# A change to a kernel

A Trainium2 kernel in Tile for eight cores. Each change is traced through the code before it is run; then its result is given, and at the end why.

## The inputs

From the reference program:

~~~python
D_MODEL = 2048
BATCH = 1
SEQ = 256
DEPTH = 1
ATTN_WIDTH = D_MODEL // 2
ATTN_HEAD_DIM = 128
N_ATTN_HEADS = ATTN_WIDTH // ATTN_HEAD_DIM
SSM_WIDTH = D_MODEL - ATTN_WIDTH
SSM_HEAD_DIM = 64
N_SSM_HEADS = SSM_WIDTH // SSM_HEAD_DIM
N_SSM_GROUPS = 2
SSM_HEADS_PER_GROUP = N_SSM_HEADS // N_SSM_GROUPS
D_STATE = 128
SSM_CONV = 4
SSM_CHUNK = 256
SSM_CONV_CH = SSM_WIDTH + 2 * N_SSM_GROUPS * D_STATE
MOBA_BLOCK = 256
MOBA_TOPK = 3
MOBA_Q_CHUNK = 32
REL_BUCKETS = 32
REL_MAX_DIST = 128
FFN_DIM = 5632
FFN_CONV = 3
IN_COLS = 3 * ATTN_WIDTH + 2 * SSM_WIDTH + 2 * N_SSM_GROUPS * D_STATE + N_SSM_HEADS
EPS = 1e-6
kernel_name = 'hymba_moba_ssd_convffn_adaln'
_drawn_inputs = setup_float32
def setup_float32(seed: int = 0) -> dict:
    key = jax.random.key(0)
    ks = jax.random.split(key, 24)
    f32 = jnp.float32
    nrm = lambda k, shape, sc: jax.random.normal(k, shape, f32) * sc
    dt0 = jnp.exp(jax.random.uniform(ks[10], (DEPTH, N_SSM_HEADS), f32)
                  * (math.log(0.1) - math.log(0.001)) + math.log(0.001))
    return {
        'x': nrm(ks[0], (BATCH, SEQ, D_MODEL), 1.0),
        'c': nrm(ks[1], (BATCH, D_MODEL), 1.0),
        'w_ada': nrm(ks[2], (DEPTH, D_MODEL, 6 * D_MODEL), 0.5 * D_MODEL ** -0.5),
        'b_ada': nrm(ks[3], (DEPTH, 6 * D_MODEL), 0.01),
        'norm_mix_g': 1.0 + nrm(ks[4], (DEPTH, D_MODEL), 0.05),
        'w_in': nrm(ks[5], (DEPTH, D_MODEL, IN_COLS), D_MODEL ** -0.5),
        'rel_bias': nrm(ks[6], (REL_BUCKETS, N_ATTN_HEADS), 0.2),
        'attn_norm_g': 1.0 + nrm(ks[7], (DEPTH, ATTN_WIDTH), 0.05),
        'conv_ssm_w': nrm(ks[8], (DEPTH, SSM_CONV, SSM_CONV_CH), SSM_CONV ** -0.5),
        'conv_ssm_b': nrm(ks[9], (DEPTH, SSM_CONV_CH), 0.01),
        'dt_bias': dt0 + jnp.log(-jnp.expm1(-dt0)),
        'a_log': jnp.log(jax.random.uniform(ks[11], (DEPTH, N_SSM_HEADS), f32, 1.0, 16.0)),
        'd_skip': 1.0 + nrm(ks[12], (DEPTH, N_SSM_HEADS), 0.1),
        'ssm_norm_g': 1.0 + nrm(ks[13], (DEPTH, SSM_WIDTH), 0.05),
        'w_out': nrm(ks[14], (DEPTH, ATTN_WIDTH + SSM_WIDTH, D_MODEL), (ATTN_WIDTH + SSM_WIDTH) ** -0.5),
        'norm_ffn_g': 1.0 + nrm(ks[15], (DEPTH, D_MODEL), 0.05),
        'w_up': nrm(ks[16], (DEPTH, D_MODEL, 2 * FFN_DIM), D_MODEL ** -0.5),
        'conv_ffn_w': nrm(ks[17], (DEPTH, FFN_CONV, 2 * FFN_DIM), FFN_CONV ** -0.5),
        'conv_ffn_b': nrm(ks[18], (DEPTH, 2 * FFN_DIM), 0.01),
        'w_down': nrm(ks[19], (DEPTH, FFN_DIM, D_MODEL), FFN_DIM ** -0.5),
        'final_norm_g': 1.0 + nrm(ks[20], (D_MODEL,), 0.05),
    }
def setup_float32(seed=0):
    import zlib
    import numpy as np
    out = dict(_drawn_inputs(seed))
    spreads = {}
    factors = {'b_ada': 3.818,
     'norm_mix_g': 3.261,
     'rel_bias': 2.914,
     'attn_norm_g': 5.412,
     'conv_ssm_b': 21.467,
     'd_skip': 111.785,
     'ssm_norm_g': 4.974,
     'norm_ffn_g': 3.674,
     'conv_ffn_b': 8.0}
    for name, (base, spread) in spreads.items():
        noise = np.random.default_rng([zlib.crc32(name.encode()), seed]).standard_normal(out[name].shape)
        drawn = base * np.exp(spread * noise) if base else spread * noise
        out[name] = __import__('jax').numpy.asarray(drawn.astype(out[name].dtype))
    for name, factor in factors.items():
        out[name] = (out[name] * factor).astype(out[name].dtype)
    return out
def setup_inputs():
    return {k: jnp.asarray(v).astype(jnp.bfloat16) for k, v in setup_float32(0).items()}
~~~

## The kernel

This version passes the check below.

~~~python
import math
import ml_dtypes
import numpy as np
import concourse.bass as bass
from concourse import mybir
BF = mybir.dt.bfloat16
F32 = mybir.dt.float32
AF = mybir.ActivationFunctionType
OP = mybir.AluOpType
AX = mybir.AxisListType
ET = mybir.EngineType
NEG = -1.0e30
EPS = 1e-6
D = 2048
S = 256
KT = 16
FF = 5632
FS = 704
GROUPS = [list(range(8))]
def input_shard_spec():
    c8 = ("core_a", "core_b", "hbm")
    c4 = ("core_b", "hbm")
    return {
        "norm_mix_g": (None, c8),
        "rel_bias": (None, c4),
        "attn_norm_g": (None, c4),
        "ssm_norm_g": (None, c4),
        "dt_bias": (None, c4),
        "a_log": (None, c4),
        "d_skip": (None, c4),
        "w_out": (None, None, c8),
        "norm_ffn_g": (None, c8),
        "w_down": (None, None, c8),
        "final_norm_g": (c8,),
    }
def _const_tables():
    i = np.arange(128)
    ident = np.eye(128, dtype=np.float32)
    flip = np.ascontiguousarray(ident[::-1])
    ones = np.ones((128, 128), np.float32)
    upper = (i[:, None] <= i[None, :]).astype(np.float32)
    big = np.concatenate([ident, flip, upper, ones, upper], axis=1)
    hot = np.zeros((33, 384), np.float32)
    m = np.arange(383)
    dist = 255 - m
    n = np.maximum(dist, 0)
    nf = np.maximum(n, 16).astype(np.float32)
    large = 16 + (np.log(nf / np.float32(16)) / np.float32(math.log(128 / 16)) * np.float32(16)).astype(np.int32)
    large = np.minimum(large, 31)
    bucket = np.where(n < 16, n, large)
    for j in range(383):
        if dist[j] >= 0:
            hot[bucket[j], j] = 1.0
        else:
            hot[32, j] = NEG
    selm = np.zeros((8, 4 * 128), np.float32)
    selm[0:4, 0:128] = 1.0 / 1024
    selm[4:6, 128:256] = 1.0 / 512
    selm[6:8, 256:384] = 1.0 / 512
    selm[:, 384:512] = 1.0 / 2048
    b = ml_dtypes.bfloat16
    return big.astype(b), hot.astype(b), selm.astype(b)
def kernel(tc, ins, outs):
    nc = tc.nc
    big_np, hot_np, sel_np = _const_tables()
    big_d = nc.inline_tensor(big_np, name="k_big")
    hot_d = nc.inline_tensor(hot_np, name="k_hot")
    sel_d = nc.inline_tensor(sel_np, name="k_sel")
    u_d = nc.dram_tensor("u_scratch", [2, 384], BF)
    x, c = ins["x"], ins["c"]
    w_ada, w_in, w_up = ins["w_ada"], ins["w_in"], ins["w_up"]
    w_out, w_down = ins["w_out"], ins["w_down"]
    pid = nc.partition_id()
    sync_dep = mybir.DependencyInfo(mybir.DependencyClass.Sync, mybir.DependencyReason.DATA)
    with (
        tc.sbuf_pool(name="sb", bufs=1) as sb,
        tc.psum_pool(name="ps", bufs=6) as psp,
        tc.psum_pool(name="acc", bufs=1) as accp,
    ):
        cnt = [0]
        def T(shape, dt=BF, name=None, tag=None, **kw):
            cnt[0] += 1
            nm = name or f"t{cnt[0]}"
            return sb.tile(shape, dt, name=nm, tag=tag or nm, **kw)
        def PS(dt=F32, name=None):
            cnt[0] += 1
            return psp.tile([128, 512 if dt == F32 else 1024], dt, name=name or f"p{cnt[0]}", tag="bank")
        dn = [accp.tile([128, 512], F32, name=f"dn{i}") for i in range(2)]
        def busy(n):
            for _ in range(n):
                nc.tensor.matmul(dn[1][:, 0:512], ident, big[:, 0:512], start=True, stop=True)
        def spin(n):
            for _ in range(n):
                nc.tensor.matmul(dn[1][:, 0:1], ident, big[:, 0:1], start=True, stop=True)
        weights = []
        def wload(out, in_, eng=None, depth=4):
            i = (eng or nc.sync).dma_start(out=out, in_=in_)
            if depth and len(weights) >= depth:
                tc.add_manual_dep(i.ins, weights[-depth].ins.name, sync_dep, reason="pace")
            weights.append(i)
            return i
        c_sb = T([16, 128], name="c_sb")
        nc.scalar.dma_start(out=c_sb[:], in_=c[0, :].rearrange("(k p) -> k p", p=128))
        big = T([128, 640], name="big")
        nc.scalar.dma_start(out=big[:], in_=big_d[:, :])
        ident = big[:, 0:128]
        flip = big[:, 128:256]
        upper = big[:, 256:384]
        ones = big[:, 384:512]
        tri_full = big[:, 256:512]
        gmask = big[:, 256:640]
        ada_src = w_ada[0].rearrange("(k p) (n c) -> p k n c", p=128, c=D)
        ada = {}
        def load_ada(kind, depth, parts=range(4), after=None):
            if kind not in ada:
                ada[kind] = T([128, KT, 256], name=f"ada{kind}", tag="ada" if kind != 5 else "H", bufs=3 if kind != 5 else 2)
            t = ada[kind]
            for h in parts:
                i = wload(t[:, 4 * h : 4 * h + 4, :], ada_src[:, 4 * h : 4 * h + 4, kind, bass.ds(pid * 256, 256)], depth=depth)
                if after is not None and h == parts[0]:
                    tc.add_manual_dep(i.ins, after.ins.name, sync_dep, reason="leave the DMA queues to the exchange")
        x_sb = T([128, 2, D], name="x_sb", tag="x0")
        for i in range(2):
            nc.sync.dma_start(out=x_sb[:, i, :], in_=x[0, 128 * i : 128 * i + 128, :])
        load_ada(1, 0)
        rows1 = T([16, 128], name="rows1")
        nc.sync.dma_start(
            out=rows1[0:12, :],
            in_=ins["b_ada"][0].rearrange("(n c) -> n c", c=D)[:, bass.ds(pid * 256, 256)].rearrange("n (i p) -> n i p", p=128),
        )
        nc.sync.dma_start(out=rows1[12:14, :], in_=ins["norm_mix_g"][0].rearrange("(i p) -> i p", p=128))
        nc.sync.dma_start(out=rows1[14:16, :], in_=ins["norm_ffn_g"][0].rearrange("(i p) -> i p", p=128))
        load_ada(0, 0)
        a = pid // 4
        arm_index = {e: 1 - a for e in (ET.PE, ET.Activation, ET.DVE)}
        j4 = pid % 4
        g2 = j4 // 2
        w_in_t = w_in[0].rearrange("(k p) c -> p k c", p=128)
        win = T([128, KT, 768], name="win", tag="A")
        wdt = T([128, KT, 4], name="wdt")
        off = [
            pid * 256 + a * 2048,
            pid * 256 + a * 2048 + 1024,
            nc.s_assert_within((1 - a) * (j4 * 256) + a * (g2 * 128 + 3072) + 2048, 2048, 5248, skip_runtime_bounds_check_because="pid is in range(8)"),
            nc.s_assert_within((1 - a) * (j4 * 256) + a * (g2 * 128 + 3200) + 2176, 2176, 5504, skip_runtime_bounds_check_because="pid is in range(8)"),
        ]
        wid = [256, 256, 128, 128]
        pos = [0, 256, 512, 640]
        def load_win(s_, after=None, parts=range(4)):
            kk = KT // 4
            for h in parts:
                i = wload(
                    win[:, kk * h : kk * h + kk, pos[s_] : pos[s_] + wid[s_]],
                    w_in_t[:, kk * h : kk * h + kk, bass.ds(off[s_], wid[s_])],
                )
                if after is not None and h == parts[0]:
                    tc.add_manual_dep(i.ins, after.ins.name, sync_dep, reason="leave the DMA queues to the exchange")
        load_win(0, parts=range(2))
        hot = T([33, 384], name="hot")
        rel = T([33, 2], name="rel")
        nc.gpsimd.memset(rel[:], 1.0)
        nc.gpsimd.dma_start(out=hot[:], in_=hot_d[:, :])
        nc.gpsimd.dma_start(out=rel[0:32, :], in_=ins["rel_bias"][:, :])
        rows2 = T([24, 128], name="rows2")
        cw = ins["conv_ssm_w"][0]
        cb = ins["conv_ssm_b"]
        nc.gpsimd.dma_start(out=rows2[0:8, :], in_=cw[:, bass.ds(j4 * 256, 256)].rearrange("t (i p) -> t i p", p=128))
        nc.gpsimd.dma_start(out=rows2[8:12, :], in_=cw[:, bass.ds(g2 * 128 + 1024, 128)])
        nc.gpsimd.dma_start(out=rows2[12:16, :], in_=cw[:, bass.ds(g2 * 128 + 1280, 128)])
        nc.gpsimd.dma_start(out=rows2[16:18, :], in_=cb[0:1, bass.ds(j4 * 256, 256)].rearrange("o (i p) -> (o i) p", p=128))
        nc.gpsimd.dma_start(out=rows2[18:19, :], in_=cb[0:1, bass.ds(g2 * 128 + 1024, 128)])
        nc.gpsimd.dma_start(out=rows2[19:20, :], in_=cb[0:1, bass.ds(g2 * 128 + 1280, 128)])
        nc.gpsimd.dma_start(out=rows2[20:22, :], in_=ins["attn_norm_g"][0].rearrange("(i p) -> i p", p=128))
        nc.gpsimd.dma_start(out=rows2[22:24, :], in_=ins["ssm_norm_g"][0].rearrange("(i p) -> i p", p=128))
        hv = T([128, 3, 4], name="hv")
        for i, nm in enumerate(("dt_bias", "a_log", "d_skip")):
            nc.gpsimd.dma_start(out=hv[:, i, :], in_=bass.AP(ins[nm], 0, [[0, 128], [1, 4]]))
        xo = T([128, 2, 256], name="xo")
        nc.gpsimd.dma_start(out=xo[:], in_=x[0].rearrange("(i p) d -> p i d", p=128)[:, :, bass.ds(pid * 256, 256)])
        nc.gpsimd.dma_start(out=wdt[:], in_=w_in_t[:, :, bass.ds(j4 * 4 + 5632, 4)])
        def columns(rows, n, name, dt=F32):
            p = PS(BF)
            nc.tensor.transpose(p[:, 0:n], rows[0:n, :], ident[0:n, 0:n])
            t = T([128, n], dt, name=name)
            nc.vector.tensor_copy(t[:], p[:, 0:n])
            return t
        def mod_dots(kind):
            p = PS()
            for i in range(2):
                for k in range(KT):
                    nc.tensor.matmul(p[:, i : i + 1], ada[kind][:, k, 128 * i : 128 * i + 128], sc[:, k : k + 1], start=(k == 0), stop=(k == KT - 1))
            return p
        def mod_vec(kind):
            p = mod_dots(kind)
            t = T([128, 2], F32, name=f"mod{kind}")
            nc.vector.tensor_tensor(t[:], p[:, 0:2], v1[:, 2 * kind : 2 * kind + 2], op=OP.add)
            return t
        def gather(dst, src, pattern):
            with tc.collective(replica_groups=GROUPS, shared_outs=[dst], sems=1) as cc:
                (recv,) = cc.sems
                inc = cc.remote_dma_broadcast_einops(dst, src, remote_sem=recv, repeat=pattern)
                cc.wait_inc(recv, inc, acquire=[dst])
        mark_t = T([128, 1], F32, name="mark_t")
        def gathers(*triples, marked=None, waits=()):
            mark = None
            with tc.collective(replica_groups=GROUPS, shared_outs=[t[0] for t in triples], sems=len(triples)) as cc:
                incs = []
                waited = 0
                for n, (d, s_, p_) in enumerate(triples):
                    incs.append(cc.remote_dma_broadcast_einops(d, s_, remote_sem=cc.sems[n], repeat=p_, sizes={"q": 4} if "q" in p_ else None))
                    if n == marked:
                        mark = tc.keep_in_program_order(nc.gpsimd.memset(mark_t[:], 0.0))
                    ready = len(triples) if n == len(triples) - 1 else waits[n] if waits else 0
                    for m in range(waited, ready):
                        cc.wait_inc(cc.sems[m], incs[m], acquire=[triples[m][0]])
                    waited = max(waited, ready)
            return mark
        sc = T([128, 16], name="sc")
        ce = T([128, 16], F32, name="ce")
        gs = T([128, 2, 2], F32, name="gs")
        gsa = T([128, 8, 2, 2], F32, name="gsa")
        junk = T([128, D], name="junk", tag="wo")
        ss = T([128, 2], F32, name="ss")
        rs = T([128, 2], F32, name="rs")
        eps_t = T([128, 1], F32, name="eps_t")
        xT = T([128, KT, S], name="xT", tag="H", bufs=2)
        hT = T([128, KT, S], name="hT", tag="H", bufs=2)
        scr = T([128, 8 * 2 * 258], name="scr", tag="E2")
        dg = scr[:, 0:2048].rearrange("p (i c) -> p i c", i=16)
        u_sb = T([2, 384], name="u_sb")
        bias_r = T([128, 2, 256], name="bias_r")
        xoT = T([128, 2, S], name="xoT")
        pad = T([128, 4, 4 + S], name="pad")
        identf = T([128, 128], F32, name="identf")
        with tc.manual_schedule(engines={ET.PE, ET.Activation, ET.DVE, ET.Pool}):
            nc.vector.memset(eps_t[:], EPS)
            nc.gpsimd.memset(pad[:], 0.0)
            nc.gpsimd.tensor_copy(identf[:], ident)
            nc.scalar.preload_act_table_set("natural_log_exp_and_others")
            pc = PS(BF)
            nc.tensor.transpose(pc[:, 0:16], c_sb[:], ident[0:16, 0:16])
            nc.scalar.activation(ce[:], pc[:, 0:16], AF.Exp, scale=-1.0)
            nc.vector.tensor_scalar(ce[:], ce[:], 1.0, None, op0=OP.add)
            nc.vector.reciprocal(ce[:], ce[:])
            nc.vector.tensor_tensor(sc[:], ce[:], pc[:, 0:16], op=OP.mult)
            spin(48)
            busy(12)
            for i in range(2):
                nc.scalar.activation(junk[:], x_sb[:, i, :], AF.Square, accum_out=ss[:, i : i + 1])
                nc.scalar.activation(rs[:, i : i + 1], ss[:, i : i + 1], AF.Ln, bias=eps_t[:], scale=1.0 / D)
                nc.scalar.activation(rs[:, i : i + 1], rs[:, i : i + 1], AF.Exp, scale=-0.5)
                nc.vector.tensor_scalar(x_sb[:, i, :], x_sb[:, i, :], rs[:, i : i + 1], None, op0=OP.mult)
            v1 = columns(rows1, 16, "v1")
            m1 = mod_vec(1)
            nc.vector.scalar_tensor_tensor(gs[:, 0, :], m1[:], 1.0, v1[:, 12:14], op0=OP.add, op1=OP.mult)
            def turn_x(q):
                p = PS(BF)
                for kk in range(4):
                    for i in range(2):
                        k = 4 * q + kk
                        nc.tensor.transpose(p[:, 256 * kk + 128 * i : 256 * kk + 128 * i + 128], x_sb[:, i, 128 * k : 128 * k + 128], ident)
                dst = xT[:, 4 * q : 4 * q + 4, :].rearrange("p k t -> p (k t)")
                if q % 2:
                    nc.vector.tensor_copy(dst, p[:])
                else:
                    nc.scalar.copy(dst, p[:])
            def shift_dots(k0, k1):
                for k in range(k0, k1):
                    for i in range(2):
                        nc.tensor.matmul(p0[i][:, 0:1], ada[0][:, k, 128 * i : 128 * i + 128], sc[:, k : k + 1], start=(k == 0), stop=(k == KT - 1))
            turn_x(0)
            turn_x(1)
            p0 = [PS() for i in range(2)]
            turn_x(2)
            shift_dots(0, 8)
            turn_x(3)
            shift_dots(8, KT)
            for i in range(2):
                gs_done = nc.vector.tensor_tensor(gs[:, 1, i : i + 1], p0[i][:, 0:1], v1[:, i : i + 1], op=OP.add)
            load_win(0, gs_done, parts=(2, 3))
            load_win(2)
            load_win(3)
            load_win(1)
            v2 = columns(rows2, 24, "v2")
            pu = PS()
            nc.tensor.matmul(pu[0:2, 0:384], rel[:], hot[:], start=True, stop=True)
            nc.vector.tensor_copy(u_sb[:], pu[0:2, 0:384])
            gather(gsa[:], gs[:], "R p a b -> S p R a b")
            nc.gpsimd.dma_start(out=u_d[:, :], in_=u_sb[:])
            busy(4)
            for k in range(KT):
                s1 = gsa[:, k // 2, 0, k % 2 : k % 2 + 1]
                s2 = gsa[:, k // 2, 1, k % 2 : k % 2 + 1]
                if k % 3 == 2:
                    nc.scalar.activation(hT[:, k, :], xT[:, k, :], AF.Identity, bias=s2, scale=s1)
                else:
                    nc.vector.tensor_scalar(hT[:, k, :], xT[:, k, :], s1, s2, op0=OP.mult, op1=OP.add)
            for i in range(8):
                nc.gpsimd.tensor_scalar(dg[:, i, :], ident, v2[:, i : i + 1], None, op0=OP.mult)
            nc.gpsimd.dma_start(out=bias_r[:], in_=bass.AP(u_d, 0, [[1, 128], [384, 2], [1, 256]]))
            for i in range(8, 16):
                nc.gpsimd.tensor_scalar(dg[:, i, :], ident, v2[:, i : i + 1], None, op0=OP.mult)
            sel = T([8, 512], name="sel")
            nc.gpsimd.dma_start(out=sel[:], in_=sel_d[:, :])
            rows3 = T([44, 128], name="rows3")
            fw = ins["conv_ffn_w"][0].rearrange("t (g c) -> t g c", c=FF)
            fb = ins["conv_ffn_b"].rearrange("t (g c) -> t g c", c=FF)
            for g in range(2):
                nc.gpsimd.dma_start(out=rows3[15 * g : 15 * g + 15, :], in_=fw[:, g, bass.ds(pid * FS, 640)].rearrange("t (i p) -> t i p", p=128))
                nc.gpsimd.dma_start(out=rows3[33 + 5 * g : 38 + 5 * g, :], in_=fb[0, g : g + 1, bass.ds(pid * FS, 640)].rearrange("o (i p) -> (o i) p", p=128))
            nc.gpsimd.dma_start(out=rows3[30:33, :].rearrange("t (g c) -> t g c", g=2), in_=fw[:, :, bass.ds(pid * FS + 640, 64)])
            nc.gpsimd.dma_start(out=rows3[43:44, :].rearrange("t (g c) -> t g c", g=2), in_=fb[:, :, bass.ds(pid * FS + 640, 64)])
            fin_g = T([128, 256], name="fin_g")
            nc.gpsimd.dma_start(out=fin_g[:], in_=bass.AP(ins["final_norm_g"], 0, [[0, 128], [1, 256]]))
        load_ada(2, 4)
        load_ada(4, 4)
        load_ada(3, 4)
        wo = T([128, KT, 256], name="wo", tag="wo")
        def load_out(h, after=None):
            i = wload(wo[:, 4 * h : 4 * h + 4, :], w_out[0].rearrange("(k p) c -> p k c", p=128)[:, 4 * h : 4 * h + 4, :])
            if after is not None:
                tc.add_manual_dep(i.ins, after.ins.name, sync_dep, reason="leave the DMA queues to the exchange")
        load_out(0)
        load_out(1)
        load_out(2)
        load_out(3)
        wu = T([128, KT, 2, FS], name="wu")
        wu_src = w_up[0].rearrange("(k p) (g c) -> p k g c", p=128, c=FF)
        def load_up(c0, c1, after=None, first=0, parts=range(8)):
            for g in range(2):
                for kq in range(4):
                    if 4 * g + kq not in parts:
                        continue
                    i = wload(wu[:, 4 * kq : 4 * kq + 4, g, c0:c1], wu_src[:, 4 * kq : 4 * kq + 4, g, bass.ds(pid * FS + c0, c1 - c0)])
                    if after is not None and 4 * g + kq == first:
                        tc.add_manual_dep(i.ins, after.ins.name, sync_dep, reason="leave the DMA queues to the exchange")
        pay1 = [T([128, S], name=f"pay1_{h}") for h in range(2)]
        st1 = T([1, 2, S], name="st1")
        def proj(p, c0, w=128, o0=0):
            for k in range(KT):
                nc.tensor.matmul(p[:, o0 : o0 + S], win[:, k, c0 : c0 + w], hT[:, k, :], start=(k == 0), stop=(k == KT - 1))
        def hilo(dst, p):
            nc.scalar.copy(dst[:, 0, :], p)
            return nc.vector.tensor_tensor(dst[:, 1, :], p, dst[:, 0, :], op=OP.subtract)
        mods = {k: T([128, 2], F32, name=f"mod{k}") for k in (2, 3, 4, 5)}
        def mod_add(kind, p):
            nc.vector.tensor_tensor(mods[kind][:], p[:, 0:2], v1[:, 2 * kind : 2 * kind + 2], op=OP.add)
        def turn_xo():
            pxo = PS(BF)
            for dt_ in range(2):
                for i in range(2):
                    nc.tensor.transpose(pxo[:, 256 * dt_ + 128 * i : 256 * dt_ + 128 * i + 128], xo[:, i, 128 * dt_ : 128 * dt_ + 128], ident)
            return pxo
        def copy_xo(pxo):
            nc.vector.tensor_copy(xoT[:].rearrange("p a t -> p (a t)"), pxo[:, 0:512])
        def attn_arm():
            qk = T([128, 4, S], name="qk")
            v_sb = T([128, 2, 256], name="v_sb")
            sq = T([128, 2, S], name="sqa")
            mx = T([128, 4], F32, name="mx")
            sm = T([128, 4], F32, name="sm")
            prs = [T([128, 384], name=f"pr{h}") for h in range(2)]
            pTs = [T([128, 384], name=f"pT{h}") for h in range(2)]
            spans = ((0, 256), (256, 384))
            def qk_proj(m):
                p = PS()
                proj(p, 128 * m)
                if m < 2:
                    nc.scalar.activation(qk[:, m, :], p[:, 0:S], AF.Identity, scale=128.0**-0.5)
                else:
                    nc.vector.tensor_copy(qk[:, m, :], p[:, 0:S])
            def logits(h):
                ps_ = PS()
                nc.tensor.matmul(ps_[:, 0:256], flip, bias_r[:, h, :], start=True, stop=False)
                nc.tensor.matmul(ps_[:, 0:256], qk[:, h, 128:256], qk[:, 2 + h, :], start=False, stop=True)
                nc.tensor.matmul(ps_[:, 256:384], flip, bias_r[:, h, 128:256], start=True, stop=False)
                nc.tensor.matmul(ps_[:, 256:384], qk[:, h, 0:128], qk[:, 2 + h, 0:128], start=False, stop=True)
                for i, (lo, hi) in enumerate(spans):
                    n = 2 * h + i
                    nc.vector.tensor_reduce(mx[:, n : n + 1], ps_[:, lo:hi], axis=AX.X, op=OP.max, negate=True)
                    nc.scalar.activation(prs[h][:, lo:hi], ps_[:, lo:hi], AF.Exp, bias=mx[:, n : n + 1], accum_out=sm[:, n : n + 1])
            def norm(h):
                nc.vector.reciprocal(sm[:, 2 * h : 2 * h + 2], sm[:, 2 * h : 2 * h + 2])
                for i, (lo, hi) in enumerate(spans):
                    nc.vector.tensor_scalar(prs[h][:, lo:hi], prs[h][:, lo:hi], sm[:, 2 * h + i : 2 * h + i + 1], None, op0=OP.mult)
            def vproj(i):
                p = PS()
                for k in range(KT):
                    nc.tensor.matmul(p[:, 0:256], hT[:, k, 128 * i : 128 * i + 128], win[:, k, 512:768], start=(k == 0), stop=(k == KT - 1))
                nc.scalar.copy(v_sb[:, i, :], p[:, 0:256])
            def turn(h):
                pt = PS(BF)
                nc.tensor.transpose(pt[:, 0:128], prs[h][:, 256:384], ident)
                nc.tensor.transpose(pt[:, 128:256], prs[h][:, 0:128], ident)
                nc.tensor.transpose(pt[:, 256:384], prs[h][:, 128:256], ident)
                nc.vector.tensor_copy(pTs[h][:], pt[:, 0:384])
            def pv(h):
                po = PS()
                nc.tensor.matmul(po[:, 0:256], v_sb[:, 0, 128 * h : 128 * h + 128], pTs[h][:, 0:256], start=True, stop=False)
                nc.tensor.matmul(po[:, 128:256], v_sb[:, 1, 128 * h : 128 * h + 128], pTs[h][:, 256:384], start=False, stop=True)
                nc.scalar.activation(sq[:, h, :], po[:, 0:256], AF.Square)
                nc.vector.tensor_scalar(pay1[h][:], po[:, 0:256], v2[:, 20 + h : 21 + h], None, op0=OP.mult)
                nc.tensor.matmul(pstat[0:1, 0:256], ones[:, 0:1], sq[:, h, :], start=(h == 0), stop=(h == 1))
            qk_proj(0)
            qk_proj(1)
            vproj(0)
            vproj(1)
            qk_proj(2)
            logits(0)
            qk_proj(3)
            logits(1)
            norm(0)
            norm(1)
            mod_add(2, mod_dots(2))
            mod_add(4, mod_dots(4))
            pstat = PS()
            turn(0)
            turn(1)
            pv(0)
            pv(1)
            hilo(st1, pstat[0:1, 0:256])
            mod_add(3, mod_dots(3))
            copy_xo(turn_xo())
            busy(14)
            for _ in range(2):
                nc.vector.memset(sm[:, 0:1], 0.0)
        def ssm_arm():
            dsk = T([128, 2], F32, name="dsk")
            ea = T([128, 4], F32, name="ea")
            nc.scalar.activation(ea[:], hv[:, 1, :], AF.Exp)
            vd = T([128, 2, 4], F32, name="vd")
            va = T([128, 2, 4], F32, name="va")
            dtv = T([128, 2, 4], F32, name="dtv")
            adt = T([128, 2, 4], F32, name="adt")
            ah = T([128, 2, 4], name="ah")
            al = T([128, 2, 4], name="al")
            xbc = T([128, 4, S], name="xbc")
            def conv_in(m, c0):
                p = PS()
                proj(p, c0)
                nc.vector.tensor_copy(pad[:, m, 4 : 4 + S], p[:, 0:S])
            def conv(m):
                p2 = PS()
                for t in range(4):
                    nc.tensor.matmul(p2[:, 0:S], dg[:, (2 * t + m if m < 2 else 4 * m + t), :], pad[:, m, 1 + t : 1 + t + S], start=(t == 0), stop=(t == 3))
                nc.scalar.activation(xbc[:, m, :], p2[:, 0:S], AF.Silu, bias=v2[:, 16 + m : 17 + m])
            conv_in(0, 0)
            pd4 = PS()
            for k in range(KT):
                nc.tensor.matmul(pd4[0:4, 0:S], wdt[:, k, :], hT[:, k, :], start=(k == 0), stop=(k == KT - 1))
            d4 = T([4, S], F32, name="d4")
            nc.scalar.copy(d4[:], pd4[0:4, 0:S])
            conv_in(1, 128)
            pd = PS()
            for i in range(2):
                nc.tensor.transpose(pd[:, 4 * i : 4 * i + 4], d4[:, 128 * i : 128 * i + 128], identf[0:4, 0:4])
            for i in range(2):
                nc.vector.tensor_tensor(vd[:, i, :], pd[:, 4 * i : 4 * i + 4], hv[:, 0, :], op=OP.add)
            nc.scalar.activation(va[:], vd[:], AF.Abs)
            nc.scalar.activation(va[:], va[:], AF.Exp, scale=-1.0)
            nc.scalar.activation(va[:], va[:], AF.Ln, bias=1.0)
            for h in range(4):
                nc.vector.tensor_copy(dsk[64 * (h % 2) : 64 * (h % 2) + 64, h // 2 : h // 2 + 1], hv[64 * (h % 2) : 64 * (h % 2) + 64, 2, h : h + 1])
            nc.vector.scalar_tensor_tensor(dtv[:], vd[:], 0.0, va[:], op0=OP.max, op1=OP.add)
            for i in range(2):
                nc.vector.scalar_tensor_tensor(adt[:, i, :], dtv[:, i, :], -1.0, ea[:], op0=OP.mult, op1=OP.mult)
            nc.vector.tensor_copy(ah[:], adt[:])
            nc.vector.tensor_tensor(al[:], adt[:], ah[:], op=OP.subtract)
            ab = scr[:, 2048:4096].rearrange("p (q i h c) -> p q i h c", q=2, i=2, h=4)
            for q_, srcq in enumerate((ah, al)):
                for i in range(2):
                    nc.vector.tensor_copy(ab[:, q_, i], srcq[:, i, :].unsqueeze(2).to_broadcast([128, 4, 128]))
            conv_in(2, 512)
            conv_in(3, 640)
            pa = PS()
            for q_, srcq in enumerate((ah, al)):
                nc.tensor.matmul(pa[:, 0:4], upper, srcq[:, 0, :], start=(q_ == 0), stop=(q_ == 1))
            for q_, srcq in enumerate((ah, al)):
                nc.tensor.matmul(pa[:, 4:8], ones, srcq[:, 0, :], start=(q_ == 0), stop=False)
                nc.tensor.matmul(pa[:, 4:8], upper, srcq[:, 1, :], start=False, stop=(q_ == 1))
            acs = T([128, 8], F32, name="acs")
            nc.vector.tensor_copy(acs[:], pa[:, 0:8])
            Lt = []
            for h in range(4):
                pe_ = PS()
                for q_ in range(2):
                    nc.tensor.matmul(pe_[:, 0:256], ab[:, q_, 0, h, :], tri_full, start=(q_ == 0), stop=False)
                    nc.tensor.matmul(pe_[:, 128:256], ab[:, q_, 1, h, :], upper, start=False, stop=(q_ == 1))
                e = T([128, 384], F32, name=f"le{h}", tag="le", bufs=2)
                nc.vector.tensor_scalar(e[:, 0:256], pe_[:, 0:256], acs[:, h : h + 1], 0.0, op0=OP.subtract, op1=OP.min)
                nc.vector.tensor_scalar(e[:, 256:384], pe_[:, 128:256], acs[:, 4 + h : 5 + h], 0.0, op0=OP.subtract, op1=OP.min)
                L = T([128, 384], name=f"L{h}")
                nc.scalar.activation(L[:], e[:], AF.Exp)
                Lt.append(L)
            conv(0)
            conv(1)
            conv(2)
            conv(3)
            zs = T([128, 2, S], name="zs")
            X = T([128, 2, 4, 64], name="X")
            sq = T([128, 2, S], name="sqs")
            ys = [T([128, S], F32, name=f"y{m}") for m in range(2)]
            pstat = PS()
            def zproj(m):
                p = PS()
                proj(p, 256 + 128 * m)
                nc.scalar.activation(zs[:, m, :], p[:, 0:S], AF.Silu)
            def tokens(m):
                px = PS(BF)
                for i in range(2):
                    nc.tensor.transpose(px[:, 128 * i : 128 * i + 128], xbc[:, m, 128 * i : 128 * i + 128], ident)
                nc.vector.tensor_tensor(
                    X[:, :, 2 * m : 2 * m + 2, :], px[:, 0:256].rearrange("p (i h d) -> p i h d", i=2, h=2),
                    dtv[:, :, 2 * m : 2 * m + 2].unsqueeze(3).to_broadcast([128, 2, 2, 64]), op=OP.mult,
                )
            def mix(m):
                py = PS()
                for hh in range(2):
                    h = 2 * m + hh
                    o = py[64 * hh : 64 * hh + 64, :]
                    nc.tensor.matmul(o[:, 0:256], X[:, 0, h, :], Lt[h][:, 0:256], start=True, stop=False)
                    nc.tensor.matmul(o[:, 128:256], X[:, 1, h, :], Lt[h][:, 256:384], start=False, stop=True)
                nc.vector.scalar_tensor_tensor(ys[m][:], xbc[:, m, :], dsk[:, m : m + 1], py[:, 0:256], op0=OP.mult, op1=OP.add)
            def finish():
                for m in range(2):
                    nc.vector.tensor_tensor(ys[m][:], ys[m][:], zs[:, m, :], op=OP.mult)
                    nc.scalar.activation(sq[:, m, :], ys[m][:], AF.Square)
                for m in range(2):
                    nc.vector.tensor_scalar(pay1[m][:], ys[m][:], v2[:, 22 + m : 23 + m], None, op0=OP.mult)
            def stat(m):
                nc.tensor.matmul(pstat[0:1, 0:256], ones[:, 0:1], sq[:, m, :], start=(m == 0), stop=(m == 1))
            zproj(0)
            tokens(0)
            tokens(1)
            pg = PS()
            nc.tensor.matmul(pg[:, 0:256], xbc[:, 2, 0:128], xbc[:, 3, :], start=True, stop=True)
            nc.tensor.matmul(pg[:, 256:384], xbc[:, 2, 128:256], xbc[:, 3, 128:256], start=True, stop=True)
            G = T([128, 384], name="G")
            nc.vector.tensor_tensor(G[:], pg[:, 0:384], gmask, op=OP.mult)
            for h in range(4):
                nc.vector.tensor_tensor(Lt[h][:], Lt[h][:], G[:], op=OP.mult)
            zproj(1)
            mix(0)
            mix(1)
            finish()
            p2_ = mod_dots(2)
            p4_ = mod_dots(4)
            p3_ = mod_dots(3)
            pxo = turn_xo()
            stat(0)
            stat(1)
            hilo(st1, pstat[0:1, 0:256])
            mod_add(2, p2_)
            mod_add(4, p4_)
            mod_add(3, p3_)
            copy_xo(pxo)
            busy(14)
            nc.scalar.preload_act_table_set("natural_log_exp_and_others")
        with tc.manual_schedule(engines={ET.PE, ET.Activation, ET.DVE}):
            for arm in tc.Switch(arm_index, 2):
                if arm == 1:
                    attn_arm()
                else:
                    ssm_arm()
        ev1 = [T([128, 8, S], name=f"ev1_{h}", tag=f"x{h}") for h in range(2)]
        sv1 = T([8, 2, S], name="sv1")
        sent = gathers(
            (ev1[0][:], pay1[0][:], "R p t -> S p R t"),
            (ev1[1][:], pay1[1][:], "R p t -> S p R t"),
            (sv1[:], st1[:], "R p a t -> S (R p) a t"),
            marked=2,
        )
        mid = tc.manual_schedule(engines={ET.PE, ET.Activation, ET.DVE})
        mid.__enter__()
        gate_m, scale_f, shift_f = mods[2], mods[4], mods[3]
        gsf = T([128, 2], F32, name="gsf")
        nc.vector.scalar_tensor_tensor(gsf[:], scale_f[:], 1.0, v1[:, 14:16], op0=OP.add, op1=OP.mult)
        load_ada(5, 4, range(4), sent)
        load_up(0, 256, parts=range(5))
        xog = T([128, 2, S], F32, name="xog")
        for i in range(2):
            nc.vector.tensor_scalar(xog[:, i, :], xoT[:, i, :], gsf[:, i : i + 1], None, op0=OP.mult)
        def sum_stat(p, n, sv):
            for q_ in range(2):
                nc.tensor.matmul(p, sel[:, 128 * n : 128 * n + 128], sv[:, q_, :], start=(q_ == 0), stop=(q_ == 1))
        def rstd(dst, p):
            nc.scalar.activation(dst, p, AF.Ln, bias=eps_t[:])
            nc.scalar.activation(dst, dst, AF.Exp, scale=-0.5)
        x1 = T([128, 2, S], F32, name="x1")
        pay2 = [T([128, 258], name=f"pay2_{i}") for i in range(2)]
        st2 = T([1, 2, S], name="st2")
        sq2 = T([128, 2, S], name="sq2", tag="sqa")
        for i in range(2):
            nc.vector.tensor_copy(pay2[i][:, 256:258], shift_f[:, i : i + 1].to_broadcast([128, 2]))
        lnv = T([128, 2, S], F32, name="lnv")
        ln0 = T([128, S], F32, name="ln0", tag="v_sb")
        ratio = T([128, 2, S], name="ratio", tag="X")
        R0 = T([128, S], F32, name="R0", tag="bias_r")
        pp = [PS() for i in range(2)]
        def out_mm(r0, r1, i, first, last):
            ks = [(r, h) for h in range(2) for r in range(r0, r1)]
            for q_, (r, h) in enumerate(ks):
                nc.tensor.matmul(
                    pp[i][:, 0:S], wo[:, 2 * r + h, 128 * i : 128 * i + 128], ev1[h][:, r, :],
                    start=(first and q_ == 0), stop=(last and q_ == len(ks) - 1),
                )
        pr0 = PS()
        sum_stat(pr0[:, 0:256], 0, sv1)
        pr1 = PS()
        for g in range(2):
            sum_stat(pr1[:, 256 * g : 256 * g + 256], 1 + g, sv1)
        nc.scalar.activation(ln0[:], pr0[:, 0:256], AF.Ln, bias=eps_t[:])
        for g in range(2):
            nc.scalar.activation(lnv[:, g, :], pr1[:, 256 * g : 256 * g + 256], AF.Ln, bias=eps_t[:])
            nc.vector.tensor_tensor(lnv[:, g, :], lnv[:, g, :], ln0[:], op=OP.subtract)
        for g in range(2):
            nc.scalar.activation(ratio[:, g, :], lnv[:, g, :], AF.Exp, scale=-0.5)
        nc.scalar.activation(R0[:], ln0[:], AF.Exp, scale=-0.5)
        for i in range(2):
            out_mm(0, 4, i, True, False)
        for g in range(2):
            for h in range(2):
                pair = ev1[h][:, 4 + 2 * g : 6 + 2 * g, :]
                nc.vector.tensor_tensor(pair, pair, ratio[:, g : g + 1, :].to_broadcast([128, 2, S]), op=OP.mult)
            for i in range(2):
                out_mm(4 + 2 * g, 6 + 2 * g, i, False, g == 1)
        tm = T([128, 2, S], F32, name="tm", tag="qk")
        for i in range(2):
            x1_near = nc.vector.scalar_tensor_tensor(tm[:, i, :], pp[i][:, 0:S], gate_m[:, i : i + 1], R0[:], op0=OP.mult, op1=OP.mult)
            nc.vector.scalar_tensor_tensor(pay2[i][:, 0:S], tm[:, i, :], gsf[:, i : i + 1], xog[:, i, :], op0=OP.mult, op1=OP.add)
        for i in range(2):
            nc.vector.tensor_tensor(x1[:, i, :], tm[:, i, :], xoT[:, i, :], op=OP.add)
            nc.scalar.activation(sq2[:, i, :], x1[:, i, :], AF.Square)
        v3 = columns(rows3, 44, "v3")
        def tap(t, idx):
            j = 15 * (idx // 5) + 5 * t + idx % 5 if idx < 10 else 30 + t
            return v3[:, j : j + 1]
        wsum = T([128, 11], F32, name="wsum")
        for g0, st_ in ((0, 0), (5, 15)):
            nc.vector.tensor_tensor(wsum[:, g0 : g0 + 5], v3[:, st_ : st_ + 5], v3[:, st_ + 5 : st_ + 10], op=OP.add)
            nc.vector.tensor_tensor(wsum[:, g0 : g0 + 5], wsum[:, g0 : g0 + 5], v3[:, st_ + 10 : st_ + 15], op=OP.add)
        nc.vector.tensor_tensor(wsum[:, 10:11], v3[:, 30:31], v3[:, 31:32], op=OP.add)
        nc.vector.tensor_tensor(wsum[:, 10:11], wsum[:, 10:11], v3[:, 32:33], op=OP.add)
        p5_ = mod_dots(5)
        busy(6)
        pst2 = PS()
        for i in range(2):
            nc.tensor.matmul(pst2[0:1, 0:S], ones[:, 0:1], sq2[:, i, :], start=(i == 0), stop=(i == 1))
        hilo(st2, pst2[0:1, 0:S])
        x1t = T([128, 2, 256], F32, name="x1t", tag="xbc")
        def turn_x1():
            for tt in range(2):
                px1 = PS()
                for i in range(2):
                    nc.tensor.transpose(px1[:, 128 * i : 128 * i + 128], x1[:, i, 128 * tt : 128 * tt + 128], identf[:])
                nc.scalar.copy(x1t[:, tt, :], px1[:, 0:256])
        gfb = T([128, 256], F32, name="gfb", tag="zs")
        gds = [T([128, 128], name=f"gd{g}") for g in range(2)]
        mod_add(5, p5_)
        for g in range(2):
            nc.vector.tensor_scalar(gds[g][:], ident, mods[5][:, g : g + 1], None, op0=OP.mult)
        ev2 = [T([128, 8, 258], name=f"ev2_{i}", tag=f"E{2 + i}") for i in range(2)]
        sv2 = T([8, 2, S], name="sv2")
        sent = gathers(
            (ev2[0][:], pay2[0][:], "R p t -> S p R t"),
            (ev2[1][:], pay2[1][:], "R p t -> S p R t"),
            (sv2[:], st2[:], "R p a t -> S (R p) a t"),
            marked=1,
            waits=(0, 2),
        )
        mid.__exit__(None, None, None)
        load_up(0, 256, sent, 5, parts=range(5, 8))
        load_up(256, 704)
        wd = T([128, 8, 6, 256], name="wd", tag="A")
        wd_src = w_down[0].rearrange("(r f) c -> f r c", r=8)
        for i in range(5):
            for rh in range(2):
                wload(wd[:, 4 * rh : 4 * rh + 4, i, :], wd_src[128 * i : 128 * i + 128, 4 * rh : 4 * rh + 4, :])
        for r in range(8):
            wload(wd[16 * r : 16 * r + 16, 0:4, 5, :], w_down[0, FS * r + 640 : FS * r + 704, :].rearrange("(q p) c -> p q c", q=4))
        Rf = T([128, S], F32, name="Rf")
        wm = T([128, KT, 2, 64], name="wm")
        def up_tile(idx):
            p = PS()
            for q_ in range(KT):
                h, r = q_ // 8, q_ % 8
                k = 2 * r + h
                if idx == 0 and q_ == 8:
                    turn_x1()
                if idx < 5:
                    lhs = wu[:, k, 0, 128 * idx : 128 * idx + 128]
                elif idx < 10:
                    lhs = wu[:, k, 1, 128 * (idx - 5) : 128 * (idx - 5) + 128]
                else:
                    lhs = wm[:, k, :, :].rearrange("p g c -> p (g c)")
                nc.tensor.matmul(p[:, 0:257], lhs, ev2[h][:, r, 0:257], start=(q_ == 0), stop=(q_ == KT - 1))
            return p
        def conv_tile(n, idx, p):
            u = T([128, 4 + S], name=f"u{n}", tag="u", bufs=4)
            nc.vector.tensor_scalar(u[:, 2:4], p[:, 256:257].to_broadcast([128, 2]), -1.0, None, op0=OP.mult)
            bia = T([128, 1], F32, name=f"bia{n}", tag="bia", bufs=4)
            nc.vector.scalar_tensor_tensor(bia[:], p[:, 256:257], wsum[:, idx : idx + 1], v3[:, 33 + idx : 34 + idx], op0=OP.mult, op1=OP.add)
            nc.vector.tensor_tensor(u[:, 4 : 4 + S], p[:, 0:S], Rf[:], op=OP.mult)
            o = T([128, S], name=f"cv{n}", tag="cv", bufs=4)
            if n < 10:
                nc.scalar.activation(o[:], u[:, 4 : 4 + S], AF.Identity, bias=bia[:], scale=tap(2, idx))
            else:
                nc.vector.tensor_scalar(o[:], u[:, 4 : 4 + S], tap(2, idx), bia[:], op0=OP.mult, op1=OP.add)
            nc.vector.scalar_tensor_tensor(o[:], u[:, 3 : 3 + S], tap(1, idx), o[:], op0=OP.mult, op1=OP.add)
            nc.vector.scalar_tensor_tensor(o[:], u[:, 2 : 2 + S], tap(0, idx), o[:], op0=OP.mult, op1=OP.add)
            return o
        evs = {}
        block = []
        n_up = 0
        for j_, i in enumerate(range(6)):
            at = T([128, S], name=f"at{i}", tag=f"L{i}" if i < 4 else None)
            sg = T([128, S], name=f"sg{i}", tag="sg", bufs=2)
            if j_ % 2 == 0:
                evp = T([128, 2, 8, S], name=f"ev3_{j_}", tag="H" if j_ < 4 else "ev3", bufs=2 if j_ < 4 else 1)
            ev = evp[:, j_ % 2]
            if i < 5:
                pg_ = up_tile(i) if i not in (1, 3) else pg_next
                if i == 2:
                    pg_next = up_tile(3)
                pv_ = up_tile(5 + i)
                if i == 0:
                    pg_next = up_tile(1)
                    prf = PS()
                    sum_stat(prf[:, 0:256], 3, sv2)
                    rstd(Rf[:], prf[:, 0:256])
                    tc.keep_in_program_order(nc.scalar.preload_act_table(AF.Silu))
                og = conv_tile(n_up, i, pg_)
                ov = conv_tile(n_up + 1, 5 + i, pv_)
                if i == 1:
                    for g in range(2):
                        tc.keep_in_program_order(nc.scalar.copy(wm[:, :, g, :], wu[:, :, g, 640:704]))
                n_up += 2
                nc.scalar.activation(sg[:], og[:], AF.Silu)
                nc.vector.tensor_tensor(at[:], sg[:], ov[:], op=OP.mult)
            else:
                om = conv_tile(n_up, 10, up_tile(10))
                n_up += 1
                vv = T([64, S], name="vlow")
                nc.vector.tensor_copy(vv[:], om[64:128, :])
                nc.scalar.activation(sg[0:64, :], om[0:64, :], AF.Silu)
                nc.vector.tensor_tensor(at[0:64, :], sg[0:64, :], vv[:], op=OP.mult)
            evs[i] = ev
            if i < 5:
                block.append((ev, at[:], "R p t -> S p R t"))
            else:
                block.append((ev[:, 0:4, :], at[0:64, :], "R (q p) t -> S (R p) q t"))
        with tc.manual_schedule(engines={ET.Pool}):
            gathers(*block, waits=(0, 0, 0, 3, 3))
        tc.keep_in_program_order(nc.scalar.preload_act_table_set("natural_log_exp_and_others"))
        order = (0, 1, 2, 3, 4, 5)
        def down(tt, tiles):
            for i in tiles:
                ev = evs[i]
                n_ = 8 if i < 5 else 4
                for r in range(n_):
                    nc.tensor.matmul(
                        dn[tt][:, 0:256], ev[:, r, 128 * tt : 128 * tt + 128], wd[:, r, i, :],
                        start=(i == 0 and r == 0), stop=(i == order[-1] and r == n_ - 1),
                    )
        with tc.manual_schedule(engines={ET.PE, ET.DVE}):
            down(0, order[:3])
            pgf = PS()
            for g in range(2):
                nc.tensor.matmul(pgf[:, 128 * g : 128 * g + 128], ones, gds[g][:], start=True, stop=True)
            nc.vector.tensor_copy(gfb[:], pgf[:, 0:256])
            down(1, order[:2])
            down(0, order[3:])
            down(1, order[2:])
        ot = T([128, 2, 8, 256], name="ot", tag="wo")
        pay4, ev4, st4, stat4, sf = [], [], [], [], []
        for tt in range(2):
            pay4.append(T([128, 256], name=f"pay4_{tt}"))
            ev4.append(T([128, 8, 256], name=f"ev4_{tt}", tag=f"x{tt}"))
            st4.append(T([128, 8], F32, name=f"st4_{tt}"))
            stat4.append(T([128, 1], F32, name=f"stat4_{tt}"))
            sf.append(T([128, 1], F32, name=f"sf{tt}"))
        def residual(tt):
            jk = T([128, 256], name=f"jk{tt}")
            x2 = T([128, 256], F32, name=f"x2_{tt}", tag=f"y{tt}")
            nc.vector.tensor_tensor(x2[:], dn[tt][:, 0:256], gfb[:], op=OP.mult)
            nc.vector.tensor_tensor(x2[:], x2[:], x1t[:, tt, :], op=OP.add)
            nc.vector.tensor_tensor(pay4[tt][:], x2[:], fin_g[:], op=OP.mult)
            nc.scalar.activation(jk[:], x2[:], AF.Square, accum_out=stat4[tt][:])
        def exchange(tt, spans):
            gathers(
                (st4[tt][:], stat4[tt][:], "R p a -> S p (R a)"),
                *[(ev4[tt][lo:hi], pay4[tt][lo:hi, :], "R p t -> S p R t") for lo, hi in spans],
            )
        def last_rstd(tt):
            nc.vector.tensor_reduce(sf[tt][:], st4[tt][:], axis=AX.X, op=OP.add)
            nc.scalar.activation(sf[tt][:], sf[tt][:], AF.Ln, bias=eps_t[:], scale=1.0 / D)
            nc.scalar.activation(sf[tt][:], sf[tt][:], AF.Exp, scale=-0.5)
        def scale_dve(tt, lo, hi):
            nc.vector.tensor_scalar(ot[lo:hi, tt, 0:6, :], ev4[tt][lo:hi, 0:6, :], sf[tt][lo:hi], None, op0=OP.mult)
        def scale_act(tt, lo, hi):
            nc.scalar.activation(ot[lo:hi, tt, 6:8, :], ev4[tt][lo:hi, 6:8, :], AF.Identity, scale=sf[tt][lo:hi])
        def store(tt, lo, hi):
            nc.sync.dma_start(out=outs[0][0, 128 * tt + lo : 128 * tt + hi, :], in_=ot[lo:hi, tt].rearrange("p r d -> p (r d)"))
        halves = ((0, 64), (64, 128))
        with tc.manual_schedule(engines={ET.DVE, ET.Activation}):
            residual(0)
            exchange(0, ((0, 128),))
            last_rstd(0)
            scale_act(0, 0, 128)
            residual(1)
            scale_dve(0, 0, 128)
            exchange(1, halves)
            store(0, 0, 128)
            last_rstd(1)
            for lo, hi in halves:
                scale_dve(1, lo, hi)
                scale_act(1, lo, hi)
                store(1, lo, hi)
~~~

## The check

Each version is built for the chip and then run in the instruction-level simulator with its race detector on. The run must end, and the outputs must be finite and agree with the reference within bounds. A version can fail by a data race, a semaphore race, a deadlock, NaN or inf, wrong values, a read of memory that it has not written, or a refusal by the build. The simulator fills memory that was never written with NaN and refuses most reads of bytes that still belong to an earlier tile. Tile gives a tile its slot at its first write; tiles of one tag take their slots in the order in which the code first writes them, while other ready work may be reordered; a deadlock over slots is found when the kernel is built. The race detector takes semaphore waits and drains, with what follows from them, as order. Queue order serves between TensorE's matmuls and transposes, except in the row-tile case below; on another engine it does not order a compute instruction's write after an earlier compute instruction's read, whatever the distance. It also counts as data races, when nothing orders them, two engines on one PSUM bank and 32-partition quadrant, reads included; two matmuls from different row tiles of one tiling mode into one bank and quadrant; and two Pool instructions in which different Q7 cores both read or both write the same 16 partitions, the cores being counted from each operand's start partition. A wait on an engine's compute instruction covers its earlier compute instructions. Most reads of SBUF or PSUM bytes last written under another tensor's name are refused, padding included.

## Change 1, to the kernel above

~~~diff
--- before.py
+++ after.py
@@ -733,7 +733,7 @@
                 ov = conv_tile(n_up + 1, 5 + i, pv_)
                 if i == 1:
                     for g in range(2):
-                        tc.keep_in_program_order(nc.scalar.copy(wm[:, :, g, :], wu[:, :, g, 640:704]))
+                        tc.keep_in_program_order(nc.gpsimd.tensor_copy(wm[:, :, g, :], wu[:, :, g, 640:704]))
                 n_up += 2
                 nc.scalar.activation(sg[:], og[:], AF.Silu)
                 nc.vector.tensor_tensor(at[:], sg[:], ov[:], op=OP.mult)
~~~

### Trace

1. The diff has one hunk. At `i == 1` of the up loop, the two copies `wm[:, :, g, :] <- wu[:, :, g, 640:704]` move from the Activation queue to the Pool queue, still wrapped in `tc.keep_in_program_order`. Buffers touched are `wm` [128, 16, 2, 64] bf16 and `wu` [128, 16, 2, 704] bf16, both in SBUF. No tile, tag, PSUM bank or named semaphore changes.

2. Is the operand legal for Pool? Both sides are SBUF, so the Trainium skill's rule that GpSimd has no PSUM access (its PSUM page) is not touched. Each operand takes 128 partitions from dim 0. The source per partition is 16 runs of 64 at step 1408, the destination 16 runs of 64 at step 128, 1024 elements each. Shapes agree: [128, 16, 64] on both sides. The kernel already runs `nc.gpsimd.tensor_copy(identf[:], ident)`, and `keep_in_program_order` already wraps a `nc.gpsimd.memset` in `gathers`. Legal.

3. Are the values the same? Trip g=0 copies columns 640..703 of group 0 to `wm[:, :, 0, :]`; g=1 does group 1. Together they fill 16*2*64 = 2048 elements per partition, the whole tile. A bf16 to bf16 copy through fp32 is exact. `up_tile(10)` reads `wm[:, k, :, :]` for k = 0..15 as [128, 128], all of it written.

4. Who writes `wu[..., 640:704]` first? `load_up(256, 704)` issues eight loads on sync, g 0..1 by kq 0..3, covering columns 256..703. All are traced before the up loop, so each copy depends on four of them, and Tile emits the waits on Pool instead of Activation. The consumer edge is Pool to PE, also tracked from the tile's accesses. Nothing is left unordered by the engine change.

5. Could two Pool instructions clash by Q7 core? Both copies start at partition 0 in source and destination, so core k serves 16k..16k+15 in both. They write different columns of those partitions through the same core. The neighbouring `mark_t` memset also starts at partition 0. The GPSIMD page of the Trainium skill warns only about one core reading what another wrote in the previous Pool instruction; here neither copy reads a Pool compute output.

6. Does the in-order Pool queue close a cycle? Before the copies in program order comes the second exchange, `marked=1, waits=(0, 2)`: sends of `ev2[0]` and `ev2[1]`, the `mark_t` memset, waits for 0 and 1, the `sv2` send, and its wait. The first of the loads `load_up(0, 256, sent, 5, parts=range(5, 8))` needs that memset, and the later loads are paced by four. Chain: memset, load of part 5, the loads of 256..704 paced behind it, copies. If a copy were ahead of the memset on Pool, the queue would block for ever. The edge `tc.add_manual_dep(i.ins, after.ins.name, sync_dep, ...)`, the pacing of `wload` and the RAW edge on `wu` together make the copy a descendant of the memset, so no legal order places it there.

7. And after the copies? `gathers(*block, waits=(0, 0, 0, 3, 3))` sits in a Pool manual schedule, traced after the loop. Its first send needs `at0`, which does not need `wm`; at worst it starts later, behind the copies. The copies need only sync-queue loads, and those loads need earlier weights, the second exchange's memset and `wu`'s own slot. None needs block 3. The `wd` loads in tag `A` come after the `wu` loads and wait for `win` readers in the finished arms. Send 5 needs `at5`, hence `wm`, hence the copies, which precede it on Pool: consistent direction.

8. Across cores: a core whose Pool waits for its own weights delays its peers' receives, yet those weights come from its local inputs and from an exchange already complete in Pool order. No core's copy waits on a peer's third exchange.

9. What did Activation lose? The two copies sat between `conv_tile` activations and the Silu of `sg`. Their waits for `wu` disappear from that queue, but PE already waits on the same loads, and no Activation instruction reads `wm` or `wu` otherwise. `conv_tile` uses `v3`, `wsum`, `Rf` and PSUM, each with its own edge.

10. Port contention: the SBUF page of the Trainium skill describes an exclusive lock between VectorE and GpSimd, which costs time and finishes when the holder does. No correctness effect follows.

11. Weighing: no fault was found. The riskiest access is the Pool read of `wu` columns behind an exchange on the same queue, closed by part 5's manual dependence on the `mark_t` memset, the pacing of the later loads and the tracked read-after-write. The forecast is a pass.

Verdict before the run: it passes the check (chance of passing: 90 in 100).

### Result

The version passed the check.

## Why change 1 passed

A near version read memory that it had not written, or went out of bounds:

~~~text
concourse.bass_interp.WorkerFailure: Worker process crashed during simulation: 1 (exit code 1), 2 (exit code 1), 3 (exit code 1), 4 (exit code 1), 5 (exit code 1), 6 (exit code 1), 7 (exit code 1), 8 (exit code 1)
Worker 1 raised RuntimeError: Attempt to read data for sbuf tensor wm_1377 (id: 115) accessed memory that's uninitialized
(The other workers' errors are in this exception's `raised`, and on stderr.)
~~~

From that version to this one:

~~~diff
--- before.py
+++ after.py
@@ -732,4 +732,7 @@
                 og = conv_tile(n_up, i, pg_)
                 ov = conv_tile(n_up + 1, 5 + i, pv_)
+                if i == 1:
+                    for g in range(2):
+                        tc.keep_in_program_order(nc.gpsimd.tensor_copy(wm[:, :, g, :], wu[:, :, g, 640:704]))
                 n_up += 2
                 nc.scalar.activation(sg[:], og[:], AF.Silu)
@@ -748,6 +751,4 @@
                 block.append((ev[:, 0:4, :], at[0:64, :], "R (q p) t -> S (R p) q t"))
         with tc.manual_schedule(engines={ET.Pool}):
-            for g in range(2):
-                nc.gpsimd.tensor_copy(wm[:, :, g, :], wu[:, :, g, 640:704])
             gathers(*block, waits=(0, 0, 0, 3, 3))
         tc.keep_in_program_order(nc.scalar.preload_act_table_set("natural_log_exp_and_others"))
~~~

The place most easily broken is where the `wm` copies stand relative to `up_tile(10)`, which reads `wm[:, k, :, :]` at i = 5. Tile finds dependences from the accesses already traced, so a read gets an edge only to a writer that the code issues before it. Here the `tensor_copy` calls stand under `if i == 1:`, four trips ahead of the read. Both columns of `g` are written, 2 × 16 × 64 = 2048 elements a partition, and the Pool-to-PE wait follows.

The near version had the same two Pool copies, but inside `with tc.manual_schedule(engines={ET.Pool}):` after the loop, behind the trace of `up_tile(10)`. The read then had no earlier writer, and its message names exactly that: tensor `wm_1377` read uninitialized. Engine and operands are identical in the two versions; the position differs, and the near version's copies stand in the Pool manual schedule without the `tc.keep_in_program_order` wrapper. The rule comes from the Tile description's access history and that message.

The move to Pool itself is safe. Both operands are in SBUF, both start at partition 0, so each Q7 core keeps its own 16 partitions. The `wu` loads are traced earlier, and the Pool work after the copies, the `block` exchange, is not needed by those loads.

On a chip. No chip run of this version is shown, and a pass in the simulator leaves that open.

The trace in hindsight. The forecast was right. Steps 3 and 4 decided it: both groups fill `wm`, and the writer is traced before the PE reader, though step 4 said only "tracked from the tile's accesses" and did not stress that the copy's place ahead of `up_tile(10)` is what makes the edge exist.

Step 8, "an exchange already complete in Pool order": false. `cc.wait_inc` by default executes nothing and holds no engine; later uses of the acquired buffers wait, so its place in Pool order alone does not complete the second exchange. The conclusion stands, since the copies need only local loads and, through their pacing, the `mark_t` memset.

The result settles the doubt about a Pool queue cycle in steps 6 and 7.

To carry over. When a copy that fills a tile is moved between engines or places in Tile code, check that it is still traced before the first read of that tile, then check that its operands suit the new engine and that nothing behind it on its queue feeds its inputs.
